# A change to a kernel

A Trainium2 kernel in Tile. Each change is traced through the code before it is run; then its result is given, and at the end why.

## The inputs

From the reference program:

~~~python
D_MODEL = 1024
BATCH = 1
SEQ = 512
DEPTH = 2
GRID_W = 64
CTX_LEN = 256
N_MIXERS = 2
N_POOL_GROUPS = 4
POOL_WINDOWS = (2, 4, 8, 16)
POOL_GROUP_DIM = D_MODEL // N_POOL_GROUPS
HEAD_DIM = 128
N_Q_HEADS = D_MODEL // HEAD_DIM
N_KV_HEADS = 2
Q_PER_KV = N_Q_HEADS // N_KV_HEADS
QKV_DIM = (N_Q_HEADS + 2 * N_KV_HEADS) * HEAD_DIM
ROPE_THETA = 10000.0
Q_BLOCK = 128
D_FF = 4 * D_MODEL
N_MOD = 6
EPS = 1e-6
N_POOL_LAYERS = (DEPTH + 1) // 2
N_ATTN_LAYERS = DEPTH // 2
kernel_name = 'hybrid_pool_attn_dit_block'
_drawn_inputs = setup_inputs
def setup_inputs(seed: int = 0) -> dict:
    key = jax.random.key(seed)
    ks = jax.random.split(key, 20)
    f32 = jnp.float32
    nrm = lambda k, shape: jax.random.normal(k, shape, f32)
    gain = lambda k, shape: 1.0 + 0.05 * nrm(k, shape)
    return {
        'x': nrm(ks[0], (BATCH, SEQ, D_MODEL)),
        'c': nrm(ks[1], (BATCH, D_MODEL)),
        'ctx': nrm(ks[2], (BATCH, CTX_LEN, D_MODEL)),
        'c_ctx': nrm(ks[3], (D_MODEL,)),
        'w_ada': nrm(ks[4], (DEPTH, D_MODEL, N_MOD * D_MODEL)) * (0.5 * D_MODEL ** -0.5),
        'b_ada': 0.01 * nrm(ks[5], (DEPTH, N_MOD * D_MODEL)),
        'g_mix_pre': gain(ks[6], (DEPTH, D_MODEL)),
        'g_mix_post': gain(ks[7], (DEPTH, D_MODEL)),
        'g_mlp_pre': gain(ks[8], (DEPTH, D_MODEL)),
        'g_mlp_post': gain(ks[9], (DEPTH, D_MODEL)),
        'w_pool': nrm(ks[10], (N_POOL_LAYERS, N_POOL_GROUPS, POOL_GROUP_DIM, POOL_GROUP_DIM)) * POOL_GROUP_DIM ** -0.5,
        'pool_scale': 1.0 + 0.1 * nrm(ks[11], (N_POOL_LAYERS, D_MODEL)),
        'w_qkv': nrm(ks[12], (N_ATTN_LAYERS, D_MODEL, QKV_DIM)) * D_MODEL ** -0.5,
        'g_q': gain(ks[13], (N_ATTN_LAYERS, HEAD_DIM)),
        'g_k': gain(ks[14], (N_ATTN_LAYERS, HEAD_DIM)),
        'w_o': nrm(ks[15], (N_ATTN_LAYERS, D_MODEL, D_MODEL)) * D_MODEL ** -0.5,
        'w_mlp_in': nrm(ks[16], (DEPTH, D_MODEL, D_FF)) * D_MODEL ** -0.5,
        'w_mlp_out': nrm(ks[17], (DEPTH, D_FF, D_MODEL)) * D_FF ** -0.5,
    }
def setup_inputs(seed=0):
    import zlib
    import numpy as np
    out = dict(_drawn_inputs(seed))
    spreads = {}
    factors = {'g_mix_pre': 3.306, 'g_mix_post': 2.891, 'g_mlp_post': 2.846, 'g_q': 8.0, 'g_k': 8.0}
    for name, (base, spread) in spreads.items():
        noise = np.random.default_rng([zlib.crc32(name.encode()), seed]).standard_normal(out[name].shape)
        drawn = base * np.exp(spread * noise) if base else spread * noise
        out[name] = __import__('jax').numpy.asarray(drawn.astype(out[name].dtype))
    for name, factor in factors.items():
        out[name] = (out[name] * factor).astype(out[name].dtype)
    return out
~~~

## The kernel

This version passes the check below.

~~~python
from contextlib import ExitStack
import numpy as np
import concourse.bass as bass
from concourse import mybir
from concourse._compat import with_exitstack
from concourse.masks import make_identity
F32 = mybir.dt.float32
F32R = mybir.dt.float32r
BF16 = mybir.dt.bfloat16
AF = mybir.ActivationFunctionType
ALU = mybir.AluOpType
AX = mybir.AxisListType
PSUM = bass.MemoryType.PSUM
P = 128
D = 1024
KT = D // P
LAT = 512
CTX = 256
TOK = LAT + CTX
NL = LAT // P
NT = TOK // P
FF = 4096
NG = FF // 256
HD = 128
NQ = 8
NKV = 2
EPS = 1e-6
HALO = 8
BW = P + 2 * HALO
SEGS = ((0, LAT), (LAT, CTX))
SH1, SC1, GT1, SH2, SC2, GT2 = range(6)
TC_OPTS = dict(schedule_with_timeline_sim=True)
class Steps:
    def __init__(self):
        self.items = []
    def at(self, t, fn, *args):
        self.items.append((t, len(self.items), fn, args))
    def run(self):
        for _, _, fn, args in sorted(self.items, key=lambda z: z[:2]):
            fn(*args)
@with_exitstack
def backbone(ctx: ExitStack, tc, x, c, ctx_in, c_ctx, w_ada, b_ada, g_mix_pre, g_mix_post,
             g_mlp_pre, g_mlp_post, w_pool, pool_scale, w_qkv, g_q, g_k, w_o, w_mlp_in,
             w_mlp_out, rope, band, out):
    nc = tc.nc
    sy, ve, sc, gp, te = nc.sync, nc.vector, nc.scalar, nc.gpsimd, nc.tensor
    const = ctx.enter_context(tc.tile_pool(name="const", bufs=1))
    small = ctx.enter_context(tc.tile_pool(name="small", bufs=8))
    rawp = ctx.enter_context(tc.tile_pool(name="rawp", bufs=3))
    tmp = ctx.enter_context(tc.tile_pool(name="tmp", bufs=3))
    psA = ctx.enter_context(tc.tile_pool(name="psA", bufs=2, space=PSUM))
    psB = ctx.enter_context(tc.tile_pool(name="psB", bufs=4, space=PSUM))
    xr = const.tile([P, NT, D], F32, name="xr")
    acc = const.tile([P, NT * D], F32, name="acc")
    gate = const.tile([P, 2, D], F32, name="gate")
    ident = const.tile([P, P], F32, name="ident")
    identr = const.tile([P, P], F32R, name="identr")
    ones = const.tile([P, P], F32, name="ones")
    cols = const.tile([P, 128], F32, name="cols")
    gpc = const.tile([P, 32], F32, name="gpc")
    cond = const.tile([P, KT, 32], F32, name="cond")
    sel = const.tile([P, 2], F32, name="sel")
    mods = [const.tile([P, 48, 2], F32, name=f"mods{i}") for i in range(2)]
    avec = [[const.tile([P, KT, 2], F32, name=f"avec{i}{s}") for s in range(2)] for i in range(2)]
    nhalf = const.tile([P, 4], F32, name="nhalf")
    junk = const.tile([P, D], BF16, name="junk")
    grow = const.tile([P, 2, HD], F32, name="grow")
    ra = const.tile([P, 2 * KT * TOK], F32R, name="ra")
    rb = const.tile([P, 18432], F32R, name="rb")
    unit = [rb[:, 6144 + 4096 * i: 6144 + 4096 * (i + 1)] for i in range(3)]
    hH = ra[:, 0:KT * TOK].rearrange("p (k n) -> p k n", n=TOK)
    hL = ra[:, KT * TOK:].rearrange("p (k n) -> p k n", n=TOK)
    accv = acc.rearrange("p (t n) -> p t n", n=D)
    def raw_load(src, width):
        t = rawp.tile([P, 2048], F32, tag="raw", name="raw")
        sy.dma_start(t.rearrange("p (a b) -> p a b", b=width), src)
        return t
    def work_tile():
        return tmp.tile([P, D], F32, tag="t", name="work")
    def sm_tile(tag):
        return small.tile([P, 8], F32, tag=tag, name=tag)
    def split(raw, hi, lo):
        sc.copy(hi, raw)
        ve.tensor_tensor(out=lo, in0=raw, in1=hi, op=ALU.subtract)
    class Ring:
        def __init__(self, slots):
            self.slots, self.n = slots, 0
        def load(self, src, width):
            raw = raw_load(src, width)
            s = self.slots[self.n % len(self.slots)]
            self.n += 1
            hi, lo = s[:, 0:2048], s[:, 2048:4096]
            split(raw, hi, lo)
            f = lambda a: a.rearrange("p (k n) -> p k n", n=width)
            return f(hi), f(lo)
    def mean_square(src, ss):
        sc.activation(junk[:, 0:src.shape[-1]], src, AF.Square, scale=float(D) ** -0.5, accum_out=ss)
    def rstd(ss, parts):
        ms, r = sm_tile("ms"), sm_tile("rs")
        gp.tensor_scalar(out=ms[:, 0:1], in0=ss[:, 0:1], scalar1=EPS if parts == 1 else ss[:, 1:2],
                         scalar2=None if parts == 1 else EPS, op0=ALU.add,
                         op1=ALU.bypass if parts == 1 else ALU.add)
        gp.tensor_tensor(out=r[:, 0:1], in0=ms[:, 0:1], in1=nhalf[:, 0:1], op=ALU.pow)
        return r
    def row_rstd(src):
        ss = sm_tile("ss")
        mean_square(src, ss[:, 0:1])
        return rstd(ss, 1)
    make_identity(nc, ident)
    ve.memset(ones, 1.0)
    ve.memset(nhalf, -0.5)
    ve.memset(cond, 0.0)
    sc.copy(identr, ident)
    pr1 = work_tile()[:, 0:P]
    pr2 = work_tile()[:, 0:P]
    ve.memset(pr2, 0.0)
    row = lambda a: a.rearrange("l (r p) -> (l r) p", p=P)
    sy.dma_start(pr2[32:40, :], row(c))
    sy.dma_start(pr2[40:48, :], c_ctx.rearrange("(r p) -> r p", p=P))
    sy.dma_start(pr1[0:96, :], row(b_ada))
    sy.dma_start(pr1[96:112, :], row(g_mix_pre))
    sy.dma_start(pr1[112:128, :], row(g_mlp_pre))
    sy.dma_start(pr2[0:16, :], row(g_mix_post))
    sy.dma_start(pr2[16:32, :], row(g_mlp_post))
    xt = x.rearrange("b (t p) d -> p (b t) d", p=P)
    ct = ctx_in.rearrange("b (t p) d -> p (b t) d", p=P)
    for t in range(NT):
        sy.dma_start(xr[:, t, :], xt[:, t, :] if t < NL else ct[:, t - NL, :])
    pp = psB.tile([P, 512], F32, tag="b", name="pp")
    te.transpose(pp[:, 128:256], pr2, ident)
    te.transpose(pp[:, 0:128], pr1, ident)
    ve.tensor_reduce(out=sel, in_=ident.rearrange("p (j c) -> p c j", c=32)[:, 0:2, :], axis=AX.X, op=ALU.add)
    sc.activation(cond[:, :, 0:2].rearrange("p k c -> p c k"),
                  pp[:, 160:176].rearrange("p (c k) -> p c k", k=KT), AF.Silu)
    ve.tensor_copy(cols, pp[:, 0:128])
    ve.tensor_copy(gpc, pp[:, 128:160])
    def ada_unit(i, m, j):
        raw = raw_load(w_ada[i, :, m * D + j * 256: m * D + (j + 1) * 256]
                       .rearrange("(k p) n -> p k n", p=P), 256).rearrange("p (k n) -> p k n", n=256)
        ps = psB.tile([P, 512], F32, tag="b", name="psada")
        for k in range(KT):
            q = 32 * (k % 4)
            te.matmul(ps[q:q + 32, 0:256], cond[:, k, :], raw[:, k, :], start=(k < 4), stop=(k >= 4))
        rows = small.tile([P, 256], F32, tag="rows", name="rows", bufs=2)
        sc.copy(rows, ps[:, 0:256])
        for b in range(2):
            te.matmul(ps[:, 256 + 2 * b:258 + 2 * b], rows[:, b * P:(b + 1) * P], sel, start=True, stop=True)
        at = m * KT + 2 * j
        ve.tensor_tensor(out=mods[i][:, at:at + 2, :], in0=ps[:, 256:260].rearrange("p (b c) -> p b c", c=2),
                         in1=cols[:, i * 48 + at: i * 48 + at + 2].unsqueeze(2).broadcast_to([P, 2, 2]),
                         op=ALU.add)
        if m in (SC1, SC2):
            s = 0 if m == SC1 else 1
            g0 = 96 + s * 16 + i * KT + 2 * j
            ve.scalar_tensor_tensor(out=avec[i][s][:, 2 * j:2 * j + 2, :], in0=mods[i][:, at:at + 2, :],
                                    scalar=1.0,
                                    in1=cols[:, g0:g0 + 2].unsqueeze(2).broadcast_to([P, 2, 2]),
                                    op0=ALU.add, op1=ALU.mult)
    def gate_rows(i, m, ci):
        gc = sm_tile("gc")
        g0 = (0 if m == GT1 else 16) + i * KT
        ve.tensor_tensor(out=gc, in0=mods[i][:, m * KT:(m + 1) * KT, ci], in1=gpc[:, g0:g0 + KT],
                         op=ALU.mult)
        dg = work_tile().rearrange("p (k n) -> p k n", n=P)
        ve.tensor_tensor(out=dg, in0=ident.unsqueeze(1).broadcast_to([P, KT, P]),
                         in1=gc.unsqueeze(2).broadcast_to([P, KT, P]), op=ALU.mult)
        for h in range(2):
            ps = psB.tile([P, 512], F32, tag="b", name="psg")
            te.matmul(ps, ones, dg[:, 4 * h:4 * h + 4, :], start=True, stop=True)
            sc.copy(gate[:, ci, 512 * h:512 * h + 512], ps)
    def gated(t, y, r, n0=0, n1=D, src=None):
        ve.scalar_tensor_tensor(out=y[:, n0:n1], in0=y[:, n0:n1] if src is None else src, scalar=r[:, 0:1],
                                in1=gate[:, 0 if t < NL else 1, n0:n1], op0=ALU.mult, op1=ALU.mult)
    def residual(t, y):
        ve.tensor_tensor(out=xr[:, t, :], in0=y, in1=xr[:, t, :], op=ALU.add)
    def scaled(dst, t, r):
        ve.tensor_scalar(out=dst, in0=xr[:, t, :], scalar1=r[:, 0:1], scalar2=None, op0=ALU.mult)
    def modulated_pair(t, i, s, hi, lo, works):
        ci = 0 if t < NL else 1
        sh = (SH1, SH2)[s] * KT
        sl = slice(t * P, (t + 2) * P)
        pss = []
        for q in range(2):
            ps = psA.tile([P, 4, 256], F32, tag="a", name="psx")
            for kk in range(4):
                k = 4 * q + kk
                for u in range(2):
                    te.transpose(ps[:, kk, u * P:(u + 1) * P], works[u][:, k * P:(k + 1) * P], ident)
            pss.append(ps)
        for q in range(2):
            h = works[q].rearrange("p (k n) -> p k n", n=256)
            for kk in range(4):
                k = 4 * q + kk
                sa, b = avec[i][s][:, k, ci:ci + 1], mods[i][:, sh + k, ci:ci + 1]
                if kk % 2:
                    ve.tensor_scalar(out=h[:, kk, :], in0=pss[q][:, kk, :], scalar1=sa, scalar2=b,
                                     op0=ALU.mult, op1=ALU.add)
                else:
                    sc.activation(h[:, kk, :], pss[q][:, kk, :], AF.Identity, scale=sa, bias=b)
            ks = slice(4 * q, 4 * q + 4)
            sc.copy(hi[:, ks, sl], h)
            ve.tensor_tensor(out=lo[:, ks, sl], in0=h, in1=hi[:, ks, sl], op=ALU.subtract)
    def xT_psum(k):
        ps = psA.tile([P, 2, 512], F32, tag="a", name="psx")
        for t in range(NT):
            q, o = divmod(t, NL)
            te.transpose(ps[:, q, o * P:(o + 1) * P], accv[:, t, k * P:(k + 1) * P], ident)
        return ps
    bands = gate.rearrange("p a n -> p (a n)")[:, 0:12 * BW].rearrange("p (v g n) -> p v g n", v=3, g=4)
    sy.dma_start(bands, band.rearrange("v g p n -> p v g n"))
    zero = rb[:, 4096:4608]
    ve.tensor_scalar(out=zero.rearrange("p (a n) -> p a n", n=P), in0=ident.unsqueeze(1).broadcast_to([P, 4, P]),
                     scalar1=0.0, scalar2=None, op0=ALU.mult)
    def mean_psum(k):
        g = k // 2
        ps = psA.tile([P, 2, 512], F32, tag="a", name="psm")
        for q, n in ((0, NL), (1, NT - NL)):
            te.matmul(ps[:, q, 0:n * P], zero[:, 0:P], zero[:, 0:n * P], start=True, stop=False)
            for i in range(n):
                v = 0 if i == 0 else (2 if i == n - 1 else 1)
                lo = max(i * P - HALO, 0)
                hi = min((i + 1) * P + HALO, n * P)
                c0 = lo - (i * P - HALO)
                te.matmul(ps[:, q, lo:hi], accv[:, q * NL + i, k * P:(k + 1) * P],
                          bands[:, v, g, c0:c0 + hi - lo], start=False, stop=(i == n - 1))
        return ps
    st = Steps()
    r0 = {}
    for t in range(NT):
        st.at(t, lambda t: r0.__setitem__(t, row_rstd(xr[:, t, :])), t)
        st.at(t + 1, lambda t: scaled(accv[:, t, :], t, r0[t]), t)
    st.run()
    st = Steps()
    wk = {}
    def centred(k):
        pm, px = mean_psum(k), xT_psum(k)
        wm, wh = work_tile(), work_tile()
        for ci, (t0, ln) in enumerate(SEGS):
            sa = avec[0][0][:, k, ci:ci + 1]
            b = mods[0][:, SH1 * KT + k, ci:ci + 1]
            sc.activation(wm[:, t0:t0 + ln], pm[:, ci, 0:ln], AF.Identity, scale=sa, bias=b)
            ve.tensor_scalar(out=wh[:, t0:t0 + ln], in0=px[:, ci, 0:ln], scalar1=sa, scalar2=b,
                             op0=ALU.mult, op1=ALU.add)
        wm = wm[:, 0:TOK]
        ve.tensor_tensor(out=wm, in0=wm, in1=wh[:, 0:TOK], op=ALU.subtract)
        sc.copy(hH[:, k, :], wm)
        wk[k] = wm
    def centred_lo(k):
        ve.tensor_tensor(out=hL[:, k, :], in0=wk[k], in1=hH[:, k, :], op=ALU.subtract)
    for j in range(4):
        st.at(2 * j, ada_unit, 0, SC1, j)
        st.at(2 * j, ada_unit, 0, SH1, j)
        for k in (2 * j, 2 * j + 1):
            st.at(k + 1, centred, k)
            st.at(k + 1.5, centred_lo, k)
    wpH, wpL = rb[:, 0:2048], rb[:, 2048:4096]
    def pool_weights():
        wraw = raw_load(w_pool[0].rearrange("g (k p) n -> p (g k) n", p=P), 256)
        pscale = work_tile()
        sy.dma_start(pscale, pool_scale[0].partition_broadcast(P))
        w4 = wraw.rearrange("p (g k n) -> p g k n", k=2, n=256)
        ve.tensor_tensor(out=w4, in0=w4, in1=pscale.rearrange("p (g n) -> p g n", n=256).unsqueeze(2)
                         .broadcast_to([P, 4, 2, 256]), op=ALU.mult)
        split(wraw, wpH, wpL)
    for j in range(4):
        st.at(7 + j, ada_unit, 0, GT1, j)
    st.at(8, pool_weights)
    st.run()
    gate_rows(0, GT1, 0)
    gate_rows(0, GT1, 1)
    wp3H = wpH.rearrange("p (k n) -> p k n", n=256)
    wp3L = wpL.rearrange("p (k n) -> p k n", n=256)
    st = Steps()
    mix = {}
    def pool_a(t):
        sl = slice(t * P, (t + 1) * P)
        pss = [psB.tile([P, 512], F32, tag="b", name="pspool") for _ in range(2)]
        for g in range(4):
            seq = [(a, b, k) for k in (2 * g, 2 * g + 1) for a, b in ((hH, wp3H), (hH, wp3L), (hL, wp3H))]
            for n, (a, b, k) in enumerate(seq):
                te.matmul(pss[g // 2][:, (g % 2) * 256:(g % 2 + 1) * 256], a[:, k, sl], b[:, k, :],
                          start=(n == 0), stop=(n == len(seq) - 1))
        ss = sm_tile("ss")
        for q in range(2):
            mean_square(pss[q], ss[:, q:q + 1])
        mix[t] = pss, rstd(ss, 2)
    def pool_b(t):
        pss, r = mix[t]
        y = work_tile()
        for q in range(2):
            gated(t, y, r, 512 * q, 512 * q + 512, pss[q])
        residual(t, y)
        mix[t] = row_rstd(xr[:, t, :])
    def pool_c(t):
        scaled(accv[:, t, :], t, mix[t])
    for t in range(NT):
        st.at(t, pool_a, t)
        st.at(t + 1, pool_b, t)
        st.at(t + 2, pool_c, t)
    ring = Ring(unit)
    def w_in(i, g, rg):
        return rg.load(w_mlp_in[i, :, g * 256:(g + 1) * 256].rearrange("(k p) n -> p k n", p=P), 256)
    def w_out(i, g, rg):
        return rg.load(w_mlp_out[i, g * 256:(g + 1) * 256, :].rearrange("(k p) n -> p k n", p=P), D)
    first = []
    for j in range(4):
        st.at(1 + 2 * j, ada_unit, 0, SC2, j)
        st.at(1 + 2 * j, ada_unit, 0, SH2, j)
    st.at(4, lambda: first.append(w_in(0, 0, ring)))
    def mlp_h(k):
        px = xT_psum(k)
        h = work_tile()
        for ci, (t0, ln) in enumerate(SEGS):
            sc.activation(h[:, t0:t0 + ln], px[:, ci, 0:ln], AF.Identity, scale=avec[0][1][:, k, ci:ci + 1],
                          bias=mods[0][:, SH2 * KT + k, ci:ci + 1])
        wk[k] = h[:, 0:TOK]
        sc.copy(hH[:, k, :], wk[k])
    for k in range(KT):
        st.at(8 + k, mlp_h, k)
        st.at(8 + k + 0.5, centred_lo, k)
    st.run()
    def mlp(i, aH, aL, rg, wi, hids, chunks_of, ntok, order, extra, last, before_last):
        tiles = ntok // P
        def in_phase(g, wH, wL):
            hi, lo = [a.rearrange("p (f n) -> p f n", n=ntok) for a in hids[g % len(hids)]]
            chunks = chunks_of(g)
            even = all(z[2] == chunks[0][2] for z in chunks)
            for f in range(2):
                ps = psA.tile([P, 2, 512], F32, tag="a", name="psin")
                fs = slice(f * P, (f + 1) * P)
                outer = [[z] for z in chunks] if g == 0 else [chunks]
                for part in outer:
                    for k in range(KT):
                        for n, (w, a) in enumerate(((wH, aH), (wH, aL), (wL, aH))):
                            for bank, t0, ln in part:
                                te.matmul(ps[:, bank, 0:ln], w[:, k, fs], a[:, k, t0:t0 + ln],
                                          start=(k == 0 and n == 0), stop=(k == KT - 1 and n == 2))
                r = work_tile()[:, 0:ntok]
                q = work_tile()[:, 0:ntok]
                nb, ln = len(chunks), chunks[0][2]
                sc.activation(r.rearrange("p (b n) -> p b n", n=ln), ps[:, 0:nb, 0:ln], AF.Relu)
                sc.activation(hi[:, f, :], r, AF.Square)
                ve.tensor_tensor(out=q, in0=r, in1=r, op=ALU.mult)
                ve.tensor_tensor(out=lo[:, f, :], in0=q, in1=hi[:, f, :], op=ALU.subtract)
            return hi, lo
        def out_tile(g, hid, w, t):
            hi, lo = hid
            wH, wL = w
            ts_ = slice(t * P, (t + 1) * P)
            pss = [psB.tile([P, 512], F32, tag="b", name="pso") for _ in range(2)]
            for f in range(2):
                for n, (a, w_) in enumerate(((hi, wH), (hi, wL), (lo, wH))):
                    for h in range(2):
                        te.matmul(pss[h], a[:, f, ts_], w_[:, f, 512 * h:512 * h + 512],
                                  start=(f == 0 and n == 0), stop=(f == 1 and n == 2))
            for h in range(2):
                d = accv[:, t, 512 * h:512 * h + 512]
                if g == 0:
                    ve.tensor_copy(d, pss[h])
                else:
                    ve.tensor_tensor(out=d, in0=d, in1=pss[h], op=ALU.add)
        hid = in_phase(0, *wi)
        for g in range(NG):
            wo = w_out(i, g, rg)
            if g + 1 < NG:
                wi = w_in(i, g + 1, rg)
            extra(g)
            if g + 1 < NG:
                nxt = in_phase(g + 1, *wi)
                for t in range(tiles):
                    out_tile(g, hid, wo, t)
                hid = nxt
        before_last()
        st = Steps()
        for n, t in enumerate(order):
            st.at(n, out_tile, NG - 1, hid, wo, t)
            last(st, n, t)
        st.run()
    todo = [(0, GT2, j) for j in range(4)]
    todo += [(1, m, j) for j in range(4) for m in (SC1, SH1)]
    later = [(1, m, j) for m in (GT1, SC2, SH2, GT2) for j in range(4)]
    def extra0(g):
        if todo:
            ada_unit(*todo.pop(0))
        if g == 6:
            gate_rows(0, GT2, 0)
            gate_rows(0, GT2, 1)
    kTH = rb[:, 0:1536].rearrange("p (h n) -> p h n", n=TOK)
    kTL = rb[:, 1536:3072].rearrange("p (h n) -> p h n", n=TOK)
    vH = rb[:, 3072:4608].rearrange("p (t n) -> p t n", n=256)
    vL = rb[:, 4608:6144].rearrange("p (t n) -> p t n", n=256)
    q32 = acc[:, 0:NL * D].rearrange("p (t n) -> p t n", n=D)
    tabs = acc[:, 4 * D:6 * D].rearrange("p (w s t n) -> p w s t n", w=2, s=2, t=NL)
    swap = lambda a, o: a.rearrange("p (h o d) -> p h o d", o=2, d=32)[:, :, o, :]
    def rope_tables():
        ropes = rope.rearrange("s (t p) n -> p s t n", p=P)
        for w in range(2):
            for s in range(2):
                sy.dma_start(tabs[:, w, s], ropes[:, s])
        for w in (1, 0):
            g = grow[:, w, :]
            ve.tensor_tensor(out=tabs[:, w, 0], in0=tabs[:, w, 0],
                             in1=g.unsqueeze(1).broadcast_to([P, NL, HD]), op=ALU.mult)
            for o in range(2):
                d = tabs[:, w, 1].rearrange("p t (h o d) -> p t h o d", o=2, d=32)[:, :, :, o, :]
                ve.tensor_tensor(out=d, in0=d, in1=swap(g, 1 - o).unsqueeze(1).broadcast_to([P, NL, 2, 32]),
                                 op=ALU.mult)
    b3 = lambda a: a.rearrange("p (h d) -> p h d", d=HD)
    def project(t, ws):
        ps = psB.tile([P, 512], F32, tag="b", name="psq")
        sl = slice(t * P, (t + 1) * P)
        for k in range(KT):
            wH, wL = ws[k // 4]
            for n, (a, w) in enumerate(((hH, wH), (hH, wL), (hL, wH))):
                te.matmul(ps, a[:, k, sl], w[:, k % 4, :], start=(k == 0 and n == 0),
                          stop=(k == KT - 1 and n == 2))
        return ps
    def head_rstd(ps, nh):
        ss, ms, r = sm_tile("ss"), sm_tile("ms"), sm_tile("rs")
        for h in range(nh):
            sc.activation(junk[:, 0:HD], ps[:, h * HD:(h + 1) * HD], AF.Square, accum_out=ss[:, h:h + 1])
        gp.tensor_scalar(out=ms[:, 0:nh], in0=ss[:, 0:nh], scalar1=1.0 / HD, scalar2=EPS, op0=ALU.mult, op1=ALU.add)
        gp.tensor_tensor(out=r[:, 0:nh], in0=ms[:, 0:nh], in1=nhalf[:, 0:nh], op=ALU.pow)
        return r
    def head_norm(ps, r, nh, w, t, out_):
        n = nh * HD
        kn = work_tile()
        a = kn[:, 0:n]
        ve.tensor_tensor(out=b3(a), in0=b3(ps[:, 0:n]), in1=r[:, 0:nh].unsqueeze(2).broadcast_to([P, nh, HD]),
                         op=ALU.mult)
        if t >= NL:
            ve.tensor_tensor(out=b3(out_), in0=b3(a), in1=grow[:, w, :].unsqueeze(1).broadcast_to([P, nh, HD]),
                             op=ALU.mult)
            return
        b = kn[:, 512:512 + n]
        for o in range(2):
            s4 = lambda z, q: z.rearrange("p (h e o d) -> p h e o d", e=2, o=2, d=32)[:, :, :, q, :]
            ve.tensor_tensor(out=s4(b, o), in0=s4(a, 1 - o),
                             in1=swap(tabs[:, w, 1, t, :], o).unsqueeze(1).broadcast_to([P, nh, 2, 32]),
                             op=ALU.mult)
        ve.tensor_tensor(out=b3(a), in0=b3(a), in1=tabs[:, w, 0, t, :].unsqueeze(1).broadcast_to([P, nh, HD]),
                         op=ALU.mult)
        ve.tensor_tensor(out=out_, in0=a, in1=b, op=ALU.add)
    chunks = {}
    def w_chunk(ch, kk):
        chunks.setdefault(ch, []).append(
            ring.load(w_qkv[0, 512 * kk:512 * kk + 512, 512 * ch:512 * ch + 512]
                      .rearrange("(k p) n -> p k n", p=P), 512))
    rs, wkt, pj = {}, {}, {}
    def norm_a(t):
        rs[t] = row_rstd(accv[:, t, :])
    def norm_b(t):
        gated(t, accv[:, t, :], rs[t])
        residual(t, accv[:, t, :])
        rs[t] = row_rstd(xr[:, t, :])
    def norm_c(t):
        wkt[t] = work_tile()
        scaled(wkt[t], t, rs[t])
    def kv_a(t):
        ps = project(t, chunks[2])
        sc.copy(vH[:, t, :], ps[:, 256:512])
        ve.tensor_tensor(out=vL[:, t, :], in0=ps[:, 256:512], in1=vH[:, t, :], op=ALU.subtract)
        pj[t] = ps, head_rstd(ps, NKV)
    def kv_b(t):
        ps, r = pj[t]
        kf = small.tile([P, 256], F32, tag="rows", name="kf", bufs=2)
        head_norm(ps, r, NKV, 1, t, kf)
        pj[t] = kf
    def kv_c(t):
        kf = pj[t]
        pk = psB.tile([P, 512], F32, tag="b", name="pk")
        for h in range(NKV):
            te.transpose(pk[:, h * P:(h + 1) * P], kf[:, h * HD:(h + 1) * HD], ident)
        pk3 = pk[:, 0:256].rearrange("p (h n) -> p h n", n=P)
        sl = slice(t * P, (t + 1) * P)
        sc.copy(kTH[:, :, sl], pk3)
        ve.tensor_tensor(out=kTL[:, :, sl], in0=pk3, in1=kTH[:, :, sl], op=ALU.subtract)
    def q_a(ch, t):
        ps = project(t, chunks[ch])
        pj[ch, t] = ps, head_rstd(ps, 4)
    def q_b(ch, t):
        ps, r = pj[ch, t]
        head_norm(ps, r, 4, 0, t, q32[:, t, 512 * ch:512 * ch + 512])
    def last0(st, n, t):
        st.at(n, norm_a, t)
        st.at(n + 1, norm_b, t)
        st.at(n + 2, norm_c, t)
        if n % 2:
            st.at(n + 2.9, lambda t: modulated_pair(t - 1, 1, 0, hH, hL, [wkt[t - 1], wkt[t]]), t)
        if n == 3:
            st.at(n, rope_tables)
        base = 6 + n
        st.at(base, kv_a, t)
        st.at(base + 1, kv_b, t)
        st.at(base + 2, kv_c, t)
        if t < NL:
            for ch in range(2):
                b2 = base + 4 * (ch + 1)
                st.at(b2, q_a, ch, t)
                st.at(b2 + 1, q_b, ch, t)
        if n == 5:
            st.at(10, w_chunk, 0, 0)
            st.at(11.5, w_chunk, 0, 1)
            st.at(11.6, w_chunk, 1, 0)
            st.at(15.5, w_chunk, 1, 1)
    def before0():
        w_chunk(2, 0)
        w_chunk(2, 1)
    sy.dma_start(grow[:, 0, :], g_q[0].partition_broadcast(P))
    sy.dma_start(grow[:, 1, :], g_k[0].partition_broadcast(P))
    ve.tensor_scalar(out=grow[:, 0, :], in0=grow[:, 0, :], scalar1=float(HD) ** -0.5, scalar2=None, op0=ALU.mult)
    hids0 = [(rb[:, 3072 * b:3072 * b + 1536], rb[:, 3072 * b + 1536:3072 * b + 3072]) for b in range(2)]
    mlp(0, hH, hL, ring, first[0], hids0, lambda g: ((0, 0, 384), (1, 384, 384)), TOK,
        (4, 5, 0, 1, 2, 3), extra0, last0, before0)
    oH = ra[:, 0:4096].rearrange("p (h n) -> p h n", n=LAT)
    oL = ra[:, 4096:8192].rearrange("p (h n) -> p h n", n=LAT)
    qTs = [(ra[:, 8192 + 1024 * b: 8192 + 1024 * b + 512], ra[:, 8192 + 1024 * b + 512: 8192 + 1024 * b + 1024])
           for b in range(2)]
    pT = [unit[2].rearrange("p (s n) -> p s n", n=LAT), ra[:, 10240:12288].rearrange("p (s n) -> p s n", n=LAT)]
    prs = [z.rearrange("p (a n) -> p a n", a=2) for z in
           (unit[1][:, 0:2 * TOK], unit[1][:, 2048:2048 + 2 * TOK], unit[0][:, 0:2 * TOK])]
    pbuf = [acc[:, 4 * D:4 * D + TOK], acc[:, 5 * D:5 * D + TOK], xr[:, 4, 0:TOK], xr[:, 5, 0:TOK]]
    aring = Ring([unit[0], unit[1], unit[2], rb[:, 0:4096]])
    def wo_unit(ch, kk):
        return aring.load(w_o[0, 512 * kk:512 * kk + 512, 512 * ch:512 * ch + 512]
                          .rearrange("(k p) n -> p k n", p=P), 512)
    steps = [(h, t) for h in range(NQ) for t in range(NL)]
    smx = {}
    def q_head(h):
        qH, qL = qTs[h % 2]
        pq = psB.tile([P, 512], F32, tag="b", name="pq")
        for t in range(NL):
            te.transpose(pq[:, t * P:(t + 1) * P], q32[:, t, h * HD:(h + 1) * HD], ident)
        sc.copy(qH, pq)
        ve.tensor_tensor(out=qL, in0=pq, in1=qH, op=ALU.subtract)
    def s_scores(i):
        h, t = steps[i]
        qH, qL = qTs[h % 2]
        kv = h // 4
        ps = psA.tile([P, 2, 512], F32, tag="a", name="pss")
        sl = slice(t * P, (t + 1) * P)
        for n, (a, b) in enumerate(((qH, kTH), (qH, kTL), (qL, kTH))):
            for c2 in range(2):
                te.matmul(ps[:, c2, 0:384], a[:, sl], b[:, kv, 384 * c2:384 * c2 + 384],
                          start=(n == 0), stop=(n == 2))
        v = ps[:, :, 0:384]
        sm = sm_tile("sm")
        ve.tensor_reduce(out=sm[:, 0:1], in_=v, axis=AX.XY, op=ALU.max, negate=True)
        sc.activation(pbuf[i % 4].rearrange("p (c n) -> p c n", n=384), v, AF.Exp, bias=sm[:, 0:1],
                      accum_out=sm[:, 1:2])
        smx[i] = sm
    def s_hi(i):
        sm = smx[i]
        ve.reciprocal(sm[:, 2:3], sm[:, 1:2])
        gp.tensor_scalar(out=prs[i % 3][:, 0, :], in0=pbuf[i % 4], scalar1=sm[:, 2:3], scalar2=None, op0=ALU.mult)
    def s_lo(i):
        ve.scalar_tensor_tensor(out=prs[i % 3][:, 1, :], in0=pbuf[i % 4], scalar=smx[i][:, 2:3],
                                in1=prs[i % 3][:, 0, :], op0=ALU.mult, op1=ALU.subtract)
    def s_turn(i):
        _, t = steps[i]
        sl = slice(t * P, (t + 1) * P)
        pr = prs[i % 3].rearrange("p a (k n) -> p (a k) n", n=P)
        for b in range(3):
            ps = psB.tile([P, 4, P], F32R, tag="b", name="pspt")
            for j in range(4):
                te.transpose(ps[:, j, :], pr[:, 4 * b + j, :], identr)
            dst = pT[b // 2][:, 4 * (b % 2):4 * (b % 2) + 4, sl]
            if b < 2 - i % 2 * 0:
                sc.copy(dst, ps)
            else:
                ve.tensor_copy(dst, ps)
    def s_values(i):
        h, t = steps[i]
        half = t // 2
        kv = h // 4
        hs = slice(kv * HD, (kv + 1) * HD)
        qs = slice(256 * half, 256 * half + 256)
        po = psB.tile([P, 512], F32, tag="b", name="po")
        for kt in range(NT):
            for n, (v, b) in enumerate(((vH, 0), (vL, 0), (vH, 1))):
                sl = 6 * b + kt
                te.matmul(po[:, 0:256], v[:, kt, hs], pT[sl // 8][:, sl % 8, qs],
                          start=(kt == 0 and n == 0), stop=(kt == NT - 1 and n == 2))
        sc.copy(oH[:, h, qs], po[:, 0:256])
        ve.tensor_tensor(out=oL[:, h, qs], in0=po[:, 0:256], in1=oH[:, h, qs], op=ALU.subtract)
    st = Steps()
    for i, (h, t) in enumerate(steps):
        if t == 0:
            st.at(i - 2, q_head, h)
        st.at(i + 0.2, s_scores, i)
        st.at(i + 1, s_hi, i)
        st.at(i + 2.1, s_lo, i)
        st.at(i + 3, s_turn, i)
        if t % 2:
            st.at(i + 4, s_values, i)
        if later and i % 2:
            st.at(i + 0.5, ada_unit, *later.pop(0))
    st.run()
    gate_rows(1, GT1, 0)
    wo = {}
    wo[0] = [wo_unit(0, 0), wo_unit(0, 1)]
    h1H = ra[:, 8192:12288].rearrange("p (k n) -> p k n", n=LAT)
    h1L = unit[0].rearrange("p (k n) -> p k n", n=LAT)
    y1 = acc[:, 0:NL * D].rearrange("p (t n) -> p t n", n=D)
    ss1, ps1, ring1 = {}, {}, Ring([unit[1], ra[:, 0:4096], ra[:, 4096:8192], unit[2]])
    def attn_out(ch, t):
        sl = slice(t * P, (t + 1) * P)
        ps = psB.tile([P, 512], F32, tag="b", name="psy")
        for k in range(KT):
            wH, wL = wo[ch][k // 4]
            for n, (a, w) in enumerate(((oH, wH), (oH, wL), (oL, wH))):
                te.matmul(ps, a[:, k, sl], w[:, k % 4, :], start=(k == 0 and n == 0),
                          stop=(k == KT - 1 and n == 2))
        if ch == 0:
            ss1[t] = sm_tile("ss")
            sc.copy(y1[:, t, 0:512], ps)
        mean_square(ps, ss1[t][:, ch:ch + 1])
        if ch:
            ps1[t] = ps
            rs[t] = rstd(ss1[t], 2)
    def attn_b(t):
        y = y1[:, t, :]
        gated(t, y, rs[t], 0, 512)
        gated(t, y, rs[t], 512, 1024, ps1[t])
        residual(t, y)
        rs[t] = row_rstd(xr[:, t, :])
    st = Steps()
    first = []
    for t in range(NL):
        st.at(t, attn_out, 0, t)
        st.at(4 + t, attn_out, 1, t)
        st.at(5 + t, attn_b, t)
        st.at(6 + t, norm_c, t)
        if t % 2:
            st.at(7 + t, lambda t: modulated_pair(t - 1, 1, 1, h1H, h1L, [wkt[t - 1], wkt[t]]), t)
    st.at(0.5, lambda: wo.__setitem__(1, [wo_unit(1, 0), wo_unit(1, 1)]))
    st.at(5.5, lambda: first.append(w_in(1, 0, ring1)))
    st.run()
    gate_rows(1, GT2, 0)
    def fin_b(t):
        y = accv[:, t, :]
        gated(t, y, rs[t])
        residual(t, y)
        sy.dma_start(out[0, t * P:(t + 1) * P, :], xr[:, t, :])
    def last1(st, n, t):
        st.at(n, norm_a, t)
        st.at(n + 1, fin_b, t)
    hids1 = [(rb[:, 4096:5120], rb[:, 5120:6144]), (rb[:, 0:1024], rb[:, 1024:2048])]
    halves = ((0, 0, 256), (1, 256, 256))
    mlp(1, h1H, h1L, ring1, first[0], hids1, lambda g: halves if g == 0 else ((0, 0, 512),), LAT,
        range(NL), lambda g: None, last1, lambda: None)
_INS = ["x", "c", "ctx", "c_ctx", "w_ada", "b_ada", "g_mix_pre", "g_mix_post", "g_mlp_pre", "g_mlp_post",
        "w_pool", "pool_scale", "w_qkv", "g_q", "g_k", "w_o", "w_mlp_in", "w_mlp_out"]
def _rope_tables():
    half = HD // 2
    t = np.arange(LAT)
    inv = np.power(np.float32(10000.0), -np.arange(0, half, 2, dtype=np.float32) / np.float32(half)).astype(np.float32)
    parts = []
    for pos in (t // 64, t % 64):
        ang = pos.astype(np.float32)[:, None] * inv
        parts.append((np.cos(ang.astype(np.float64)), np.sin(ang.astype(np.float64))))
    cs = np.concatenate([parts[0][0], parts[0][0], parts[1][0], parts[1][0]], axis=1)
    sn = np.concatenate([-parts[0][1], parts[0][1], -parts[1][1], parts[1][1]], axis=1)
    return np.stack([cs, sn]).astype(np.float32)
def _pool_bands():
    out = np.zeros((3, 4, P, BW), np.float64)
    length = 3 * P
    for g in range(4):
        w = 2 << g
        for v in range(3):
            for t in range(v * P - HALO, (v + 1) * P + HALO):
                if not 0 <= t < length:
                    continue
                lo, hi = max(t - w // 2, 0), min(t + w - w // 2, length)
                for u in range(max(lo, v * P), min(hi, (v + 1) * P)):
                    out[v, g, u - v * P, t - (v * P - HALO)] = 1.0 / (hi - lo)
    return out.astype(np.float32)
def kernel(**inputs):
    import concourse.bacc as _bacc
    import concourse.tile as _tile
    from concourse.bass_utils import run_bass_kernel_spmd as _run
    nc = _bacc.Bacc("TRN2", target_bir_lowering=False, num_devices=1, dynamic_dma_scratch_size=1024)
    arrays = {f"in_{n}": np.ascontiguousarray(inputs[n]) for n in _INS}
    arrays["in_rope"] = _rope_tables()
    arrays["in_band"] = _pool_bands()
    args = [nc.dram_tensor(n, a.shape, mybir.dt.from_np(a.dtype), kind="ExternalInput").ap()
            for n, a in arrays.items()]
    res = nc.dram_tensor("out_0", (1, LAT, D), F32, kind="ExternalOutput").ap()
    with _tile.TileContext(nc, **TC_OPTS) as tc:
        backbone(tc, *args, res)
    r = _run(nc, [arrays], core_ids=[0])
    return r.results[0]["out_0"]
~~~

## The check

Each version is built for the chip and then run in the instruction-level simulator with its race detector on. The run must end, and the outputs must be finite and agree with the reference within bounds. A version can fail by a data race, a semaphore race, a deadlock, NaN or inf, wrong values, a read of memory that it has not written, or a refusal by the build. The simulator fills memory that was never written with NaN and refuses most reads of bytes that still belong to an earlier tile. Tile gives a tile its slot at its first write; tiles of one tag take their slots in the order in which the code first writes them, while other ready work may be reordered; a deadlock over slots is found when the kernel is built.

## Change 1, to the kernel above

~~~diff
--- before.py
+++ after.py
@@ -180,23 +180,25 @@
         sh = (SH1, SH2)[s] * KT
         sl = slice(t * P, (t + 2) * P)
         pss = []
-        for q in range(2):
-            ps = psA.tile([P, 4, 256], F32, tag="a", name="psx")
-            for kk in range(4):
-                k = 4 * q + kk
+        for q in range(4):
+            ps = psB.tile([P, 2, 256], F32, tag="b", name="psx")
+            for kk in range(2):
+                k = 2 * q + kk
                 for u in range(2):
                     te.transpose(ps[:, kk, u * P:(u + 1) * P], works[u][:, k * P:(k + 1) * P], ident)
             pss.append(ps)
-        for q in range(2):
-            h = works[q].rearrange("p (k n) -> p k n", n=256)
-            for kk in range(4):
-                k = 4 * q + kk
+        for q in range(4):
+            h = works[q // 2][:, 512 * (q % 2):512 * (q % 2) + 512].rearrange("p (k n) -> p k n", n=256)
+            for kk in range(2):
+                k = 2 * q + kk
                 sa, b = avec[i][s][:, k, ci:ci + 1], mods[i][:, sh + k, ci:ci + 1]
                 if kk % 2:
                     ve.tensor_scalar(out=h[:, kk, :], in0=pss[q][:, kk, :], scalar1=sa, scalar2=b,
                                      op0=ALU.mult, op1=ALU.add)
                 else:
                     sc.activation(h[:, kk, :], pss[q][:, kk, :], AF.Identity, scale=sa, bias=b)
+        for q in range(2):
+            h = works[q].rearrange("p (k n) -> p k n", n=256)
             ks = slice(4 * q, 4 * q + 4)
             sc.copy(hi[:, ks, sl], h)
             ve.tensor_tensor(out=lo[:, ks, sl], in0=h, in1=hi[:, ks, sl], op=ALU.subtract)
@@ -224,14 +226,11 @@
                 te.matmul(ps[:, q, lo:hi], accv[:, q * NL + i, k * P:(k + 1) * P],
                           bands[:, v, g, c0:c0 + hi - lo], start=False, stop=(i == n - 1))
         return ps
-    st = Steps()
-    r0 = {}
-    for t in range(NT):
-        st.at(t, lambda t: r0.__setitem__(t, row_rstd(xr[:, t, :])), t)
-        st.at(t + 1, lambda t: scaled(accv[:, t, :], t, r0[t]), t)
-    st.run()
-    st = Steps()
-    wk = {}
+    wk, rs, wkt, mix, first = {}, {}, {}, {}, []
+    def rows_a(t):
+        rs[t] = row_rstd(xr[:, t, :])
+    def rows_b(t):
+        scaled(accv[:, t, :], t, rs[t])
     def centred(k):
         pm, px = mean_psum(k), xT_psum(k)
         wm, wh = work_tile(), work_tile()
@@ -247,31 +246,17 @@
         wk[k] = wm
     def centred_lo(k):
         ve.tensor_tensor(out=hL[:, k, :], in0=wk[k], in1=hH[:, k, :], op=ALU.subtract)
-    for j in range(4):
-        st.at(2 * j, ada_unit, 0, SC1, j)
-        st.at(2 * j, ada_unit, 0, SH1, j)
-        for k in (2 * j, 2 * j + 1):
-            st.at(k + 1, centred, k)
-            st.at(k + 1.5, centred_lo, k)
     wpH, wpL = rb[:, 0:2048], rb[:, 2048:4096]
+    wp3H = wpH.rearrange("p (k n) -> p k n", n=256)
+    wp3L = wpL.rearrange("p (k n) -> p k n", n=256)
     def pool_weights():
         wraw = raw_load(w_pool[0].rearrange("g (k p) n -> p (g k) n", p=P), 256)
-        pscale = work_tile()
+        pscale = accv[:, NT - 1, :]
         sy.dma_start(pscale, pool_scale[0].partition_broadcast(P))
         w4 = wraw.rearrange("p (g k n) -> p g k n", k=2, n=256)
         ve.tensor_tensor(out=w4, in0=w4, in1=pscale.rearrange("p (g n) -> p g n", n=256).unsqueeze(2)
                          .broadcast_to([P, 4, 2, 256]), op=ALU.mult)
         split(wraw, wpH, wpL)
-    for j in range(4):
-        st.at(7 + j, ada_unit, 0, GT1, j)
-    st.at(8, pool_weights)
-    st.run()
-    gate_rows(0, GT1, 0)
-    gate_rows(0, GT1, 1)
-    wp3H = wpH.rearrange("p (k n) -> p k n", n=256)
-    wp3L = wpL.rearrange("p (k n) -> p k n", n=256)
-    st = Steps()
-    mix = {}
     def pool_a(t):
         sl = slice(t * P, (t + 1) * P)
         pss = [psB.tile([P, 512], F32, tag="b", name="pspool") for _ in range(2)]
@@ -286,59 +271,69 @@
         mix[t] = pss, rstd(ss, 2)
     def pool_b(t):
         pss, r = mix[t]
-        y = work_tile()
         for q in range(2):
-            gated(t, y, r, 512 * q, 512 * q + 512, pss[q])
-        residual(t, y)
-        mix[t] = row_rstd(xr[:, t, :])
-    def pool_c(t):
-        scaled(accv[:, t, :], t, mix[t])
-    for t in range(NT):
-        st.at(t, pool_a, t)
-        st.at(t + 1, pool_b, t)
-        st.at(t + 2, pool_c, t)
+            gated(t, accv[:, t, :], r, 512 * q, 512 * q + 512, pss[q])
+    def norm_r(t):
+        residual(t, accv[:, t, :])
+    def norm_s(t):
+        rs[t] = row_rstd(xr[:, t, :])
+    def norm_c(t):
+        wkt[t] = work_tile()
+        scaled(wkt[t], t, rs[t])
+    def norm_pair(t, i, s, hi, lo):
+        modulated_pair(t, i, s, hi, lo, [wkt[t], wkt[t + 1]])
     ring = Ring(unit)
     def w_in(i, g, rg):
         return rg.load(w_mlp_in[i, :, g * 256:(g + 1) * 256].rearrange("(k p) n -> p k n", p=P), 256)
     def w_out(i, g, rg):
         return rg.load(w_mlp_out[i, g * 256:(g + 1) * 256, :].rearrange("(k p) n -> p k n", p=P), D)
-    first = []
+    st = Steps()
+    for t in range(NT):
+        st.at(4 + 1.5 * t, rows_a, t)
+        st.at(5.6 + 1.5 * t, rows_b, t)
+    for u in range(8):
+        st.at(15 + 2.9 * u, ada_unit, 0, (SC1, SH1)[u % 2], u // 2)
+    for k in range(KT):
+        st.at(20.5 + 4.6 * k, centred, k)
+        st.at(20.5 + 4.6 * k + 2.5, centred_lo, k)
     for j in range(4):
-        st.at(1 + 2 * j, ada_unit, 0, SC2, j)
-        st.at(1 + 2 * j, ada_unit, 0, SH2, j)
-    st.at(4, lambda: first.append(w_in(0, 0, ring)))
-    def mlp_h(k):
-        px = xT_psum(k)
-        h = work_tile()
-        for ci, (t0, ln) in enumerate(SEGS):
-            sc.activation(h[:, t0:t0 + ln], px[:, ci, 0:ln], AF.Identity, scale=avec[0][1][:, k, ci:ci + 1],
-                          bias=mods[0][:, SH2 * KT + k, ci:ci + 1])
-        wk[k] = h[:, 0:TOK]
-        sc.copy(hH[:, k, :], wk[k])
-    for k in range(KT):
-        st.at(8 + k, mlp_h, k)
-        st.at(8 + k + 0.5, centred_lo, k)
+        st.at(41 + 2.9 * j, ada_unit, 0, GT1, j)
+    st.at(53.5, pool_weights)
+    st.at(54, gate_rows, 0, GT1, 0)
+    st.at(60, gate_rows, 0, GT1, 1)
+    for u in range(8):
+        st.at(57 + 3.2 * u, ada_unit, 0, (SC2, SH2)[u % 2], u // 2)
+    st.at(70, lambda: first.append(w_in(0, 0, ring)))
+    T = 4.6
+    for t in range(NT):
+        b = 56 + T * t
+        st.at(b, pool_a, t)
+        st.at(b + 1.0 * T, pool_b, t)
+        st.at(b + 1.3 * T, norm_r, t)
+        st.at(b + 1.6 * T, norm_s, t)
+        st.at(b + 2.1 * T, norm_c, t)
+        if t % 2:
+            st.at(b + 2.3 * T, norm_pair, t - 1, 0, 1, hH, hL)
     st.run()
     def mlp(i, aH, aL, rg, wi, hids, chunks_of, ntok, order, extra, last, before_last):
         tiles = ntok // P
         def in_phase(g, wH, wL):
             hi, lo = [a.rearrange("p (f n) -> p f n", n=ntok) for a in hids[g % len(hids)]]
-            chunks = chunks_of(g)
-            even = all(z[2] == chunks[0][2] for z in chunks)
+            chunks, pieces = chunks_of(g)
             for f in range(2):
                 ps = psA.tile([P, 2, 512], F32, tag="a", name="psin")
                 fs = slice(f * P, (f + 1) * P)
-                outer = [[z] for z in chunks] if g == 0 else [chunks]
-                for part in outer:
+                for part in chunks:
                     for k in range(KT):
                         for n, (w, a) in enumerate(((wH, aH), (wH, aL), (wL, aH))):
-                            for bank, t0, ln in part:
-                                te.matmul(ps[:, bank, 0:ln], w[:, k, fs], a[:, k, t0:t0 + ln],
+                            for bank, o, t0, ln in part:
+                                te.matmul(ps[:, bank, o:o + ln], w[:, k, fs], a[:, k, t0:t0 + ln],
                                           start=(k == 0 and n == 0), stop=(k == KT - 1 and n == 2))
                 r = work_tile()[:, 0:ntok]
                 q = work_tile()[:, 0:ntok]
-                nb, ln = len(chunks), chunks[0][2]
-                sc.activation(r.rearrange("p (b n) -> p b n", n=ln), ps[:, 0:nb, 0:ln], AF.Relu)
+                for b0, nb, ln, t0 in pieces:
+                    sc.activation(r[:, t0:t0 + nb * ln].rearrange("p (b n) -> p b n", n=ln),
+                                  ps[:, b0:b0 + nb, 0:ln], AF.Relu)
                 sc.activation(hi[:, f, :], r, AF.Square)
                 ve.tensor_tensor(out=q, in0=r, in1=r, op=ALU.mult)
                 ve.tensor_tensor(out=lo[:, f, :], in0=q, in1=hi[:, f, :], op=ALU.subtract)
@@ -373,7 +368,7 @@
         before_last()
         st = Steps()
         for n, t in enumerate(order):
-            st.at(n, out_tile, NG - 1, hid, wo, t)
+            st.at(2.6 * n, out_tile, NG - 1, hid, wo, t)
             last(st, n, t)
         st.run()
     todo = [(0, GT2, j) for j in range(4)]
@@ -446,16 +441,11 @@
         chunks.setdefault(ch, []).append(
             ring.load(w_qkv[0, 512 * kk:512 * kk + 512, 512 * ch:512 * ch + 512]
                       .rearrange("(k p) n -> p k n", p=P), 512))
-    rs, wkt, pj = {}, {}, {}
+    pj = {}
     def norm_a(t):
         rs[t] = row_rstd(accv[:, t, :])
-    def norm_b(t):
+    def norm_g(t):
         gated(t, accv[:, t, :], rs[t])
-        residual(t, accv[:, t, :])
-        rs[t] = row_rstd(xr[:, t, :])
-    def norm_c(t):
-        wkt[t] = work_tile()
-        scaled(wkt[t], t, rs[t])
     def kv_a(t):
         ps = project(t, chunks[2])
         sc.copy(vH[:, t, :], ps[:, 256:512])
@@ -482,35 +472,44 @@
         ps, r = pj[ch, t]
         head_norm(ps, r, 4, 0, t, q32[:, t, 512 * ch:512 * ch + 512])
     def last0(st, n, t):
-        st.at(n, norm_a, t)
-        st.at(n + 1, norm_b, t)
-        st.at(n + 2, norm_c, t)
+        b = 2.6 * n
+        st.at(b + 2.6, norm_a, t)
+        st.at(b + 6.5, norm_g, t)
+        st.at(b + 8, norm_r, t)
+        st.at(b + 9, norm_s, t)
+        st.at(b + 12, norm_c, t)
         if n % 2:
-            st.at(n + 2.9, lambda t: modulated_pair(t - 1, 1, 0, hH, hL, [wkt[t - 1], wkt[t]]), t)
+            st.at(b + 13, norm_pair, t - 1, 1, 0, hH, hL)
         if n == 3:
-            st.at(n, rope_tables)
-        base = 6 + n
-        st.at(base, kv_a, t)
-        st.at(base + 1, kv_b, t)
-        st.at(base + 2, kv_c, t)
+            st.at(b + 8, rope_tables)
+        b = 22 + 6 * n
+        st.at(b, kv_a, t)
+        st.at(b + 6.5, kv_b, t)
+        st.at(b + 12.5, kv_c, t)
         if t < NL:
             for ch in range(2):
-                b2 = base + 4 * (ch + 1)
-                st.at(b2, q_a, ch, t)
-                st.at(b2 + 1, q_b, ch, t)
+                c = 60 + 5.2 * (t + 4 * ch)
+                st.at(c, q_a, ch, t)
+                st.at(c + 6, q_b, ch, t)
         if n == 5:
-            st.at(10, w_chunk, 0, 0)
-            st.at(11.5, w_chunk, 0, 1)
-            st.at(11.6, w_chunk, 1, 0)
-            st.at(15.5, w_chunk, 1, 1)
+            st.at(50, w_chunk, 0, 0)
+            st.at(53, w_chunk, 0, 1)
+            st.at(54, w_chunk, 1, 0)
+            st.at(77, w_chunk, 1, 1)
+            for u in range(12):
+                st.at(14 + 3.4 * u, ada_unit, *later.pop(0))
     def before0():
         w_chunk(2, 0)
         w_chunk(2, 1)
     sy.dma_start(grow[:, 0, :], g_q[0].partition_broadcast(P))
     sy.dma_start(grow[:, 1, :], g_k[0].partition_broadcast(P))
     ve.tensor_scalar(out=grow[:, 0, :], in0=grow[:, 0, :], scalar1=float(HD) ** -0.5, scalar2=None, op0=ALU.mult)
+    def chunks0(g):
+        if g == 0:
+            return [[(0, 0, 0, 256)], [(0, 256, 256, 256)], [(1, 0, 512, 256)]], [(0, 1, 512, 0), (1, 1, 256, 512)]
+        return [[(0, 0, 0, 384), (1, 0, 384, 384)]], [(0, 2, 384, 0)]
     hids0 = [(rb[:, 3072 * b:3072 * b + 1536], rb[:, 3072 * b + 1536:3072 * b + 3072]) for b in range(2)]
-    mlp(0, hH, hL, ring, first[0], hids0, lambda g: ((0, 0, 384), (1, 384, 384)), TOK,
+    mlp(0, hH, hL, ring, first[0], hids0, chunks0, TOK,
         (4, 5, 0, 1, 2, 3), extra0, last0, before0)
     oH = ra[:, 0:4096].rearrange("p (h n) -> p h n", n=LAT)
     oL = ra[:, 4096:8192].rearrange("p (h n) -> p h n", n=LAT)
@@ -618,23 +617,26 @@
         if ch:
             ps1[t] = ps
             rs[t] = rstd(ss1[t], 2)
-    def attn_b(t):
+    def attn_g(t):
         y = y1[:, t, :]
         gated(t, y, rs[t], 0, 512)
         gated(t, y, rs[t], 512, 1024, ps1[t])
-        residual(t, y)
-        rs[t] = row_rstd(xr[:, t, :])
     st = Steps()
     first = []
     for t in range(NL):
-        st.at(t, attn_out, 0, t)
-        st.at(4 + t, attn_out, 1, t)
-        st.at(5 + t, attn_b, t)
-        st.at(6 + t, norm_c, t)
+        st.at(5.2 * t, attn_out, 0, t)
+        b = 21 + 5.2 * t
+        st.at(b, attn_out, 1, t)
+        st.at(b + 5.3, attn_g, t)
+        st.at(b + 6.5, norm_r, t)
+        st.at(b + 7.5, norm_s, t)
+        st.at(b + 10, norm_c, t)
         if t % 2:
-            st.at(7 + t, lambda t: modulated_pair(t - 1, 1, 1, h1H, h1L, [wkt[t - 1], wkt[t]]), t)
-    st.at(0.5, lambda: wo.__setitem__(1, [wo_unit(1, 0), wo_unit(1, 1)]))
-    st.at(5.5, lambda: first.append(w_in(1, 0, ring1)))
+            st.at(b + 11, norm_pair, t - 1, 1, 1, h1H, h1L)
+    st.at(2, lambda: wo.__setitem__(1, [wo_unit(1, 0), wo_unit(1, 1)]))
+    st.at(24, lambda: first.append(w_in(1, 0, ring1)))
+    while later:
+        st.at(46 - 2 * len(later), ada_unit, *later.pop(0))
     st.run()
     gate_rows(1, GT2, 0)
     def fin_b(t):
@@ -643,11 +645,14 @@
         residual(t, y)
         sy.dma_start(out[0, t * P:(t + 1) * P, :], xr[:, t, :])
     def last1(st, n, t):
-        st.at(n, norm_a, t)
-        st.at(n + 1, fin_b, t)
+        st.at(2.6 * n + 2.7, norm_a, t)
+        st.at(2.6 * n + 5.3, fin_b, t)
     hids1 = [(rb[:, 4096:5120], rb[:, 5120:6144]), (rb[:, 0:1024], rb[:, 1024:2048])]
-    halves = ((0, 0, 256), (1, 256, 256))
-    mlp(1, h1H, h1L, ring1, first[0], hids1, lambda g: halves if g == 0 else ((0, 0, 512),), LAT,
+    def chunks1(g):
+        if g == 0:
+            return [[(0, 0, 0, 256)], [(1, 0, 256, 256)]], [(0, 2, 256, 0)]
+        return [[(0, 0, 0, 512)]], [(0, 1, 512, 0)]
+    mlp(1, h1H, h1L, ring1, first[0], hids1, chunks1, LAT,
         range(NL), lambda g: None, last1, lambda: None)
 _INS = ["x", "c", "ctx", "c_ctx", "w_ada", "b_ada", "g_mix_pre", "g_mix_post", "g_mlp_pre", "g_mlp_post",
         "w_pool", "pool_scale", "w_qkv", "g_q", "g_k", "w_o", "w_mlp_in", "w_mlp_out"]
~~~

### Trace

1. Hunks in order.
- `modulated_pair`: four one-bank psB tiles (tag "b", bufs=4) replace two two-bank psA tiles; the evacuation writes 512-column halves of `works`.
- Opening: `rows_a`/`rows_b` replace the `r0` steps; the shared `wk, rs, wkt, mix, first` come earlier.
- Pool weights: `pscale` moves to `accv[:, 5, :]`.
- Pool phase: `pool_b` writes `accv[:, t, :]`; `norm_r`, `norm_s`, `norm_c`, `norm_pair` replace `pool_c`/`mlp_h`; one step list carries everything, with new times.
- `in_phase`: chunks become (bank, offset, t0, ln) plus pieces.
- `last0`: new times, and twelve `later` units popped there.
- Attention output: `attn_g`, new times, a `while later` loop for any `later` units still left.
- `last1` and `chunks1`: new times and the new chunk form.

2. `modulated_pair` operands. `[P, 2, 256]` F32 is 2048 bytes, one bank. Tile q holds k = 2q and 2q+1. `h` for q=0 is `works[0][:, 0:512]`, q=1 `works[0][:, 512:1024]`, q=2 `works[1][:, 0:512]`, q=3 `works[1][:, 512:1024]`. The later view `works[0]` as (k n) holds k=0..3, matching `ks` 0..3. Layout closes.

3. Can psB slots deadlock there? At the first `norm_pair` (time worked out in step 6), `pool_a(3)` (69.8) holds two tiles until `pool_b(3)` (74.4), so two slots remain for four psx tiles. psx0's evacuation overwrites `works[0][:, 0:512]`, read only by the transposes of q=0 and 1, so it can go and free a slot for psx2. psx2's evacuation overwrites `works[1][:, 0:512]`, again read only by q=0 and 1, and frees a slot for psx3. In addition, `pool_b(3)` needs only `pss`, `r`, `gate` and `accv[:, 3]`, so as ready work it can go ahead. No cycle is shown.

4. Opening schedule. `rows_a(t)` is at 4+1.5t, `rows_b(t)` at 5.6+1.5t: t=0 gives 4 and 5.6, t=5 gives 11.5 and 13.1. `ada_unit` for SC1/SH1 falls at 15, 17.9, 20.8, 23.7, 26.6, 29.5, 32.4, 35.3. `centred(0)` at 20.5 needs j=0 (15, 17.9). `centred(2)` at 29.7 needs j=1 (20.8, 23.7). `centred(6)` at 48.1 needs j=3 (32.4, 35.3). Every `avec[0][0]` and SH1 column is written before it is read. Closed.

5. Does `pscale` or `gate` overwrite live data? `centred(7)` at 52.7 is the last reader of `accv` and `bands`. `pool_weights` is at 53.5, and `gate_rows` at 54 and 60, after the GT1 units at 41 to 49.7. `pool_a(0)` at 56 follows the weights, and `centred_lo(7)` at 55.2 precedes it. `pool_b(5)` at 83.6 rewrites `accv[:, 5]` long after `pscale` is consumed. Closed.

6. The pool schedule against the modulation vectors. `b = 56 + T * t` with T=4.6. For t=1, b=60.6 and `st.at(b + 2.3 * T, norm_pair, t - 1, 0, 1, hH, hL)` gives 60.6+10.58 = 71.18. For t=3 it is 80.38, for t=5 89.58. `norm_pair` with i=0, s=1 reads `avec[0][1][:, k]` and `mods[0][:, 24 + k]` for all k=0..7.
The writers are `st.at(57 + 3.2 * u, ada_unit, 0, (SC2, SH2)[u % 2], u // 2)`:
- u=0 SC2 j=0 57.0; u=1 SH2 j=0 60.2
- u=2 SC2 j=1 63.4; u=3 SH2 j=1 66.6
- u=4 SC2 j=2 69.8; u=5 SH2 j=2 73.0
- u=6 SC2 j=3 76.2; u=7 SH2 j=3 79.4
Question: does the first pair at 71.18 read columns not yet written? Unit j covers k=2j and 2j+1. SC2 for k=0..5 is written; k=6,7 come at 76.2. SH2 for k=0..3 is written; k=4,5 come at 73.0 and k=6,7 at 79.4.

7. Could another writer cover those bytes? `mods` and `avec` are const tiles with no memset (`ve.memset` covers only `ones`, `nhalf`, `cond`, `pr2`). `ada_unit` alone writes them, at `mods[i][:, at:at + 2, :]` and `avec[i][s][:, 2 * j:2 * j + 2, :]`. For SH2 j=2, at = 3·8+4 = 28, so `mods[0][:, 28:32]` is unwritten at 71.18. `Steps.run` sorts by time and then calls each function, so the code itself issues the read first. Dependency tracking follows that order: the later write becomes a write after the read and cannot be moved ahead of it. The removed code placed the last SC2/SH2 units at 7 and `mlp_h(0)` at 8, so that cover is gone. The first bad instruction in the pair is the k=4 activation in `modulated_pair`, whose `bias=b` is `mods[0][:, 28, 0:1]`. The fault holds on every schedule. The pairs at 80.38 and 89.58 come after 79.4 and are fine.

8. Work tiles in this phase: `norm_c(0)` 65.66, `norm_c(1)` 70.26, pair 71.18, `norm_c(2)` 74.86, with three bufs. The two live tiles are consumed before two more are needed. The pair writes `hH` columns 0:256, which `pool_a(0)` and `pool_a(1)` have already read. Closed.

9. Chunks. For g=0 in the first MLP, tokens 0:256 and 256:512 go to bank 0 at offsets 0 and 256, and 512:768 to bank 1. The groups run one after the other. The second `start` in bank 0 clears has_written bits, not data, as the Trainium skill's PSUM page says, so the finished first group keeps its values. Pieces (0,1,512,0) and (1,1,256,512) cover all 768. For g>0, two banks of 384 give 768. `chunks1` covers 512 both ways. Closed.

10. `last0`: the pairs fall at 15.6, 20.8 and 26. `kv_a` for t=4 is at 22, after 15.6; t=0 (n=2) is at 34, after 20.8; t=2 (n=4) is at 46. `rope_tables` at 15.8 overwrites `accv` tiles 4 and 5, last read by `norm_r` at 8 and 10.6. `q_a` starts at 60, after chunks 0 at 50 and 53. `later` holds sixteen units: twelve go here, covering GT1, SC2 and SH2, and four (GT2) in attention, before `gate_rows(1, GT2, 0)`. Closed.

11. Weighing. The slot question in step 3 is only a possibility, and it closes. Step 6 is certain: the first `norm_pair` consumes `mods[0][:, 28:32]` and `avec[0][1][:, 6:8]` before any instruction has written them. NaN downstream would be the consequence of that read. The forecast is a failure by a read of never-written memory, met at the k=4 bias of the first pair.

Verdict before the run: it reads memory that it has not written, or goes out of bounds (chance of passing: 3 in 100).

### Result

The version read memory that it had not written, or went out of bounds.

~~~text
RuntimeError: Attempt to read data for sbuf tensor mods0_83 (id: 16) accessed memory that's uninitialized
~~~

## Trying a fix

Steps 6 and 7 of the trace already found this fault: the message's `mods0_83` is the const tile `mods[0]`, whose columns 28:32 the pair at 71.18 reads before the unit at 73.0. A repair has to place all eight SC2/SH2 units before 71.18; shortening their spacing leaves the pool steps alone.

~~~diff
--- before.py
+++ after.py
@@ -303,5 +303,5 @@
     st.at(60, gate_rows, 0, GT1, 1)
     for u in range(8):
-        st.at(57 + 3.2 * u, ada_unit, 0, (SC2, SH2)[u % 2], u // 2)
+        st.at(57 + 1.9 * u, ada_unit, 0, (SC2, SH2)[u % 2], u // 2)
     st.at(70, lambda: first.append(w_in(0, 0, ring)))
     T = 4.6
~~~

The units now fall at 57, 58.9 and so on to 70.3, so every SC2 and SH2 column is written before the pair at 71.18. Each unit takes one psB tile and finishes with it, beside at most four held by pool tiles whose `pool_b` needs no further slot. The raw and rows tiles are likewise released within each unit. Later slot orders in `last0` and the attention output were hidden by this fault, but their counts close, so a pass is likely. Chance of passing: 88 in 100.

The patched version passed the check.

The run confirms that spacing the units at 1.9, the last at 70.3, removes the early read; the patched version was not run on a chip. The patch cures the fault and gives up only the wider 3.2 spacing. One claim is too strong: "has to place all eight SC2/SH2 units before 71.18". Moving the first pair past 79.4, still before `norm_c(3)` at 79.46, would also restore the order. The try also calls the later slot orders "hidden by this fault". They were not: a deadlock over slots is found when the kernel is built, and the first version was built and reached the run. Only what would follow the refused read in the run was hidden. The hunks of change 1 were run only together, so the pass is of all of them with the patch and tests none alone.

## Why change 1 failed

`Steps.run` sorts by time and emits in that order, and a read needs an earlier write of the same bytes; that deciding rule comes from the check. The passing kernel was protected by its times: the last SC2/SH2 unit at 7, `mlp_h(0)` at 8.

By the code a chip would be harmed (not run): shift columns for k=4..7 and scale columns for k=6,7 would be whatever SBUF held.

The trace in hindsight. The forecast was right. Step 6 decided it by comparing the pair's time with those of the SH2 units, and step 7 ruled out any other writer. The slot doubt of step 3 was no obstacle: the error came from running, so the build found no cycle over slots, and the patched version passed too. The first run stopped at the read and settled nothing about steps 9 and 10; the pass of the patched version supports their values in the simulator. The NaN of step 11 was not reached, because the read itself was refused.

To carry over. When steps of a time-sorted list are given new times, compute each consumer's time and the last producer's time for every column it reads, above all when a consumer of one column becomes one that reads all columns at once.
